# A change to a kernel

A Trainium2 kernel in raw Bass. Each change is traced through the code before it is run; then its result is given, and at the end why.

## The inputs

From the reference program:

~~~python
D_MODEL = 1024
BATCH = 1
SEQ = 512
DEPTH = 1
MEM_LEN = 256
ATT_W = D_MODEL // 2
ATT_HD = 64
ATT_HEADS = ATT_W // ATT_HD
DILATED = ((128, 1), (512, 4), (2048, 16))
BLK = 128
ML_W = D_MODEL // 2
ML_HEADS = 4
ML_HD = ML_W // ML_HEADS
CHUNK = 128
CONV_K = 4
MIX_W = ATT_W + ML_W
SPLITS = [ATT_W, 2 * ATT_W, 3 * ATT_W, 3 * ATT_W + 2 * ML_W, 3 * ATT_W + 3 * ML_W, 3 * ATT_W + 4 * ML_W]
W_IN = 3 * ATT_W + 4 * ML_W + 2 * ML_HEADS
XA_HEADS = 4
XA_HD = D_MODEL // XA_HEADS
D_FF = ((8 * D_MODEL // 3 + 255) // 256) * 256
REL_BUCKETS = 32
REL_MAX_DIST = 2048
ALPHA = (2 * DEPTH) ** 0.25
BETA = (8 * DEPTH) ** -0.25
LN_EPS = 1e-5
NEG = -1e30
kernel_name = 'hymba_dilated_mlstm_macaron_deepnorm'
_drawn_inputs = setup_inputs
def setup_inputs(seed: int = 0) -> dict:
    key = jax.random.key(seed)
    ks = jax.random.split(key, 20)
    f32 = jnp.float32
    nrm = lambda k, shape, scale: jax.random.normal(k, shape, f32) * scale
    return {
        'x': nrm(ks[0], (BATCH, SEQ, D_MODEL), 1.0),
        'mem': nrm(ks[1], (BATCH, MEM_LEN, D_MODEL), 1.0),
        'rel_bias': nrm(ks[2], (REL_BUCKETS, ATT_HEADS), 0.1),
        'ln_g': 1.0 + nrm(ks[3], (DEPTH, 4, D_MODEL), 0.02),
        'ln_b': nrm(ks[4], (DEPTH, 4, D_MODEL), 0.02),
        'ffn_w_gate': nrm(ks[5], (DEPTH, 2, D_MODEL, D_FF), D_MODEL ** -0.5),
        'ffn_w_up': nrm(ks[6], (DEPTH, 2, D_MODEL, D_FF), D_MODEL ** -0.5),
        'ffn_w_down': nrm(ks[7], (DEPTH, 2, D_FF, D_MODEL), BETA * D_FF ** -0.5),
        'w_in': nrm(ks[8], (DEPTH, D_MODEL, W_IN), D_MODEL ** -0.5),
        'conv_w': nrm(ks[9], (DEPTH, CONV_K, 2 * ML_W), CONV_K ** -0.5),
        'conv_b': nrm(ks[10], (DEPTH, 2 * ML_W), 0.02),
        'ig_bias': nrm(ks[11], (DEPTH, ML_HEADS), 0.1),
        'fg_bias': jnp.linspace(3.0, 6.0, ML_HEADS, dtype=f32)[None] + nrm(ks[12], (DEPTH, ML_HEADS), 0.1),
        'ml_norm_g': 1.0 + nrm(ks[13], (DEPTH, ML_W), 0.02),
        'w_out': nrm(ks[14], (DEPTH, MIX_W, D_MODEL), BETA * MIX_W ** -0.5),
        'xq_w': nrm(ks[15], (DEPTH, D_MODEL, D_MODEL), D_MODEL ** -0.5),
        'xkv_w': nrm(ks[16], (DEPTH, D_MODEL, 2 * D_MODEL), D_MODEL ** -0.5),
        'xo_w': nrm(ks[17], (DEPTH, D_MODEL, D_MODEL), BETA * D_MODEL ** -0.5),
    }
def setup_inputs(seed=0):
    import zlib
    import numpy as np
    out = dict(_drawn_inputs(seed))
    spreads = {}
    factors = {'rel_bias': 8.0, 'conv_b': 8.0, 'ig_bias': 8.0, 'ml_norm_g': 8.0}
    for name, (base, spread) in spreads.items():
        noise = np.random.default_rng([zlib.crc32(name.encode()), seed]).standard_normal(out[name].shape)
        drawn = base * np.exp(spread * noise) if base else spread * noise
        out[name] = __import__('jax').numpy.asarray(drawn.astype(out[name].dtype))
    for name, factor in factors.items():
        out[name] = (out[name] * factor).astype(out[name].dtype)
    return out
~~~

## The kernel

This version passes the check below. Parts that the changes do not touch are left out, as marked.

~~~python
import math
from contextlib import ExitStack
import concourse.bass as bass
from concourse import mybir
F32 = mybir.dt.float32
F32R = mybir.dt.float32r
ALU = mybir.AluOpType
ACT = mybir.ActivationFunctionType
AXX = mybir.AxisListType.X
P = 128
LN_EPS = 1e-5
ALPHA = 2 ** 0.25
# ... lines 13 to 15 left out
TAIL = 4
# ... lines 17 to 19 left out
class Steps:
    def __init__(self, eng, sem):
        self.eng, self.sem, self.base, self.k = eng, sem, 0, 0
    def inc(self, ins):
        self.k += 1
        ins.then_inc(self.sem, 1)
    def link(self, ins):
        self.inc(ins)
        self.eng.wait_ge(self.sem, self.base + self.k)
    def enter(self, i, per):
        self.outer = self.base + self.k
        self.base, self.k = self.outer + i * per, 0
    def leave(self, rounds, per):
# ... lines 33 to 39 stand in the diff
    NB = S // P
    MB = mem.shape[1] // P
    FT = FF // P
    AH = rel_bias.shape[1]
    AW = D // 2
    HD = AW // AH
    PAIRS = AH // 2
    MH = ig_bias.shape[1]
    MW = D // 2
    XH = 4
    XSCALE = (D // XH) ** -0.5
    CK = conv_w.shape[1]
    DIST = onehot.shape[1]
    GW = 32 + MH
    NA = AH * NB
    NX = XH * NB
    assert (S, D, MB, MW // MH, KT, HD, CK) == (512, 1024, 2, P, 8, 64, 4)
# ... lines 57 to 83 left out
    with ctx:
        KB = 1024
# ... lines 86 to 89 left out
        def at(name, shape, offset, dt=F32):
            return nc.alloc_sbuf_tensor_at(name, shape, dt, offset=offset)
        def sb(name, shape, dt=F32):
            n = 4
            for s in shape[1:]:
                n *= s
            t = at(name, shape, cursor[0], dt)
            cursor[0] += -(-n // 32) * 32
            assert cursor[0] <= start + size, "SBUF is full"
            return t
        xn = sb("xn", [P, NB, D])
        whi = [sb(f"whi{s}", [P, D], F32R) for s in range(SPL)]
# ... lines 102 to 108 stand in the diff
        ccol = sb("ccol", [P, CK * KT + KT])
        nmax = sb("nmax", [P, NA])
        rsum = sb("rsum", [P, NA])
        rinv = sb("rinv", [P, NA])
        acol = sb("acol", [P, NB, MH])
        emin = sb("emin", [P, NB, MH])
        den = sb("den", [P, NB])
        hst = sb("hst", [P, NB, 6])
        hmv = sb("hmv", [P, MH, NB, 2])
        hrs = sb("hrs", [P, MH, NB])
        xsum = sb("xsum", [P, NB, 2])
        nmean = sb("nmean", [P, NB])
        sqsum = sb("sqsum", [P, NB])
        rstd = sb("rstd", [P, NB])
        eps_col = sb("eps_col", [P, 1])
        gb_at = cursor[0]
        gb = at("gb", [P, 2, D], gb_at)
        craw = [at(f"craw{s}", [P, S + CK - 1], gb_at + s * 2080) for s in range(2)]
        cy = [at(f"cy{s}", [P, S], gb_at + 4160 + s * 2048) for s in range(2)]
        cursor[0] += 4160 + 4096
        hs_at = cursor[0]
        hhi = [at(f"hhi{s}", [P, S], hs_at + s * 4 * KB, F32R) for s in range(SPL)]
        hlo = [at(f"hlo{s}", [P, S], hs_at + s * 4 * KB + 2 * KB, F32R) for s in range(SPL)]
        oh_sb = at("oh_sb", [onehot.shape[0], DIST], hs_at)
        lnm_sb = at("lnm_sb", [AH, DIST], hs_at + 4 * DIST)
        tb_sb = at("tb_sb", [AH, DIST], hs_at + 8 * DIST)
        wg_raw = at("wg_raw", [P, KT, GW], hs_at + 12 * KB)
# ... lines 136 to 141 stand in the diff
        ar = cursor[0]
        XTF = [0, ar + 121 * KB // 2]
        xth = [at("xth0", [P, KT, S], ar, F32R), at("xth1", [P, KT, S], ar + 32 * KB, F32R),
               at("xth2", [P, KT, S], ar, F32R), at("xth3", [P, KT, S], XTF[1], F32R)]
        xtl = [at("xtl0", [P, KT, S], ar + 16 * KB, F32R), at("xtl1", [P, KT, S], ar + 48 * KB, F32R),
               at("xtl2", [P, KT, S], ar + 16 * KB, F32R), at("xtl3", [P, KT, S], XTF[1] + 16 * KB, F32R)]
        hb = [at("h0", [P, FT * S], ar + 32 * KB), at("h1", [P, FT * S], ar)]
        eg = [[at(f"eg0_{s}", [P, S], ar + (76 + 2 * s) * KB) for s in range(3)],
              [at(f"eg1_{s}", [P, S], ar + (44 + 2 * s) * KB) for s in range(3)]]
        mt = [None, at("mt1", [P, KT * S], ar), at("mt2", [P, KT * S], ar + 32 * KB)]
        r_ig, r_f, r_a, r_e, r_one, r_sum = (at(f"gate_row{s}", [MH, S], ar + (2 + 2 * s) * KB) for s in range(6))
        qk = [at(f"qk{s}", [P, S], ar + (16 + 2 * s) * KB) for s in range(4)]
        om = at("om", [P, NB, MW], ar + 24 * KB)
        pt = [at(f"pt{s}", [P, S], ar + (64 + 2 * s) * KB) for s in range(PTS)]
        ob = [at(f"ob{s}", [P, NB, P], ar + (74 + 2 * s if s < 2 else 52 + 2 * s) * KB) for s in range(MH)]
        ew = [at(f"ew{s}", [P, S], ar + (78 + 2 * s) * KB) for s in range(2)]
        vx = at("vx", [P, NB, MH, P + 1], ar + 82 * KB)
        grow = at("grow", [MH, S], ar + 82 * KB + NB * MH * (P + 1) * 4)
        wg_hi = at("wg_hi", [P, KT, GW], ar + 82 * KB + NB * MH * (P + 1) * 4, F32R)
        wg_lo = at("wg_lo", [P, KT, GW], ar + 82 * KB + NB * MH * (P + 1) * 4 + KT * GW * 4, F32R)
        mth = at("mth", [P, KT, MB * P], ar + 32 * KB, F32R)
        mtl = at("mtl", [P, KT, MB * P], ar + 40 * KB, F32R)
        km = at("km", [P, KT, MB * P], ar + 48 * KB)
        xpt = [at(f"xpt{s}", [P, MB, S], ar + (56 + 4 * s) * KB) for s in range(2)]
        xp = [at(f"xp{s}", [P, MB * P], ar + (64 + s) * KB) for s in range(3)]
        vmem = at("vmem", [P, MB, D], ar + 72 * KB)
        qx = [at(f"qx{s}", [P, S], ar + (80 + 2 * s) * KB) for s in range(4)]
        squares = [at(f"squares{n}", [P, D], ar + (64 if n < 2 else 32) * KB) for n in range(4)]
        centered = [at(f"centered{n}", [P, D], ar + (68 if n < 2 else 36) * KB) for n in range(4)]
        cursor[0] += 185 * KB // 2
        assert cursor[0] <= start + size, (cursor[0], start + size)
        ps = [ctx.enter_context(nc.psum_tensor(f"ps{b}", [P, 512], F32)) for b in range(8)]
        def sem(name):
            return ctx.enter_context(nc.semaphore(name))
# ... lines 176 to 183 left out
        pool_ok = sem("pool_ok")
        pool_step = sem("pool_step")
# ... lines 186 to 200 left out
        xtr_done = sem("xtr_done")
        xhi_done = sem("xhi_done")
        xlo_done = sem("xlo_done")
        brow_ready = sem("brow_ready")
        brow_done = sem("brow_done")
        pj_ev = sem("pj_ev")
        grow_ready = sem("grow_ready")
        f_ready = sem("f_ready")
        ig_done = sem("ig_done")
# ... lines 210 to 215 stand in the diff
        lg_ready = sem("lg_ready")
        lg_done = sem("lg_done")
        nmax_done = sem("nmax_done")
        p_done = sem("p_done")
        tr_done = sem("tr_done")
        pt_done = sem("pt_done")
        pv_done = sem("pv_done")
        o_done = sem("o_done")
        ot_done = sem("ot_done")
        mt_ev = sem("mt_ev")
        conv_y = sem("conv_y")
# ... lines 227 to 233 stand in the diff
        st_done = sem("st_done")
        mpv_done = sem("mpv_done")
        fin1_done = sem("fin1_done")
        hvar_done = sem("hvar_done")
        hr_done = sem("hr_done")
        hn_done = sem("hn_done")
        mtr_done = sem("mtr_done")
        mhi_done = sem("mhi_done")
        mlo_done = sem("mlo_done")
        xv_ev = sem("xv_ev")
        xk_ev = sem("xk_ev")
        xq_ev = sem("xq_ev")
# ... lines 246 to 256 left out
        def _(sp):
# ... lines 258 to 260 left out
            def load(c, src, i=None, rearr=True):
# ... lines 262 to 264 left out
                if len(src.shape) == 3:
                    dst = dst.rearrange("p (k c) -> p k c", k=src.shape[1])
# ... lines 267 to 275 left out
                    for j in range(3):
                        up_tile(j, i)
                up_tile(FT - 1)
                d0 = u0 + 2 * FT
                with sp.Fori(0, (FT - TAIL) // SPL) as i:
                    for j in range(SPL):
                        load(d0 + j, w_down[0, n, bass.ds(j * P + i * (SPL * P), P), :], i)
                for k in range(FT - TAIL, FT):
                    load(d0 + k, w_down[0, n, k * P:(k + 1) * P, :])
# ... lines 285 to 292 stand in the diff
            load(3, cols(w_up[0, 0], P))
            load_x(3)
            ffn(0)
            def rows4(u, c0):
                v = w_in[0, :, c0:c0 + 512].rearrange("(k p) c -> p k c", p=P)
                for t in range(4):
                    load(u + t, v[:, 2 * t:2 * t + 2, :])
            def conv_pair(h):
                load(U_CONV[2 * h], cols(w_in[0], 3 * AW + h * P))
# ... lines 302 to 312 left out
            for t in range(KT):
                load(U_XK + t, cols(xkv_w[0], t * P))
            for k in range(KT):
                load(U_WO + k, w_out[0, k * P:(k + 1) * P, :])
            for k in range(KT):
                load(U_XV + k, xkv_w[0, k * P:(k + 1) * P, D:2 * D])
            for t in range(KT):
                load(U_XQ + t, cols(xq_w[0], t * P))
            for k in range(KT):
                load(U_XO + k, xo_w[0, k * P:(k + 1) * P, :])
            ffn(1)
            for b in range(NB):
                for h in range(2):
                    c = slice(h * 512, h * 512 + 512)
                    sp.wait_ge(out_ready, 2 * b + h + 1)
                    sp.dma_start(out[0, b * P:(b + 1) * P, c], xn[:, b, c]).then_inc(row_out, 16)
            sp.wait_ge(row_out, 16 * 2 * NB)
# ... lines 330 to 342 stand in the diff
            pool.dma_start(relb[:, :], rel_bias).then_inc(small_in, 16)
            pool.dma_start(lnm_sb[:, :], lnm).then_inc(small_in, 16)
# ... lines 345 to 351 stand in the diff
                               w_in[0, :, c:c + MH].rearrange("(k p) c -> p k c", p=P)).then_inc(small_in, 16)
            nc.gpsimd.memset(vx[:, :, :, :], 1.0).then_inc(pool_ok, 1)
            def load_gb(n):
                pool.dma_start(gb[:, 0, :], ln_g[0, n].partition_broadcast(P)).then_inc(gb_in, 16)
                pool.dma_start(gb[:, 1, :], ln_b[0, n].partition_broadcast(P)).then_inc(gb_in, 16)
            load_gb(0)
            pool.wait_ge(brow_done, 1)
            pool.dma_start(bias_rows, tb_sb[:, :].unsqueeze(1).to_broadcast([AH, P, DIST])).then_inc(scr_out, 16)
            pool.wait_ge(scr_out, 16)
            pool.wait_ge(unit_used, U_VA)
            for h in range(AH):
                if h >= 2:
# ... lines 364 to 369 stand in the diff
                for j in range(NB):
                    pool.wait_ge(e_done, NB * h + j + 1)
                    blk = ew[j % 2][:, 0:P]
                    nc.gpsimd.affine_select(out=blk, in_=blk, compare_op=ALU.is_ge, fill=0.0, base=0,
                                            pattern=[[1, P]], channel_multiplier=-1).then_inc(em_done, 1)
                if h == 2:
                    pool.wait_ge(conv_out, 2 * MH)
                    load_gb(1)
            for n in (2, 3):
# ... lines 379 to 381 left out
        def _(pe):
            mm = nc.tensor.matmul
            def need(u, i=None):
                pe.wait_ge(lo_done, lin(u + 1, SPL, i))
            def three(dst, lh, ll, rh, rl, start, stop):
                mm(dst, lh, rh, start=start, stop=False)
                mm(dst, lh, rl, start=False, stop=False)
                return mm(dst, ll, rh, start=False, stop=stop)
# ... lines 390 to 396 left out
            def transpose_rows(n, b):
# ... lines 398 to 401 left out
                for k in range(KT):
                    last = nc.tensor.transpose(ps[2 * b + k // 4][:, (k % 4) * P:(k % 4 + 1) * P],
                                               xn[:, b, k * P:(k + 1) * P], ident[:, :])
# ... lines 405 to 431 left out
            def product(n, k, b, start, stop, halves=(0, 1)):
                u0, nk, h0 = DOWN[n]
                u, s = u0 + k, (h0 + k) % SPL
                for half in halves:
                    c = slice(half * 512, half * 512 + 512)
                    last = three(ps[2 * b + half][:, :], hhi[s][:, b * P:(b + 1) * P],
                                 hlo[s][:, b * P:(b + 1) * P], whi[u % SPL][:, c], wlo[u % SPL][:, c],
                                 start, stop)
                return last
            def need_both(n, k, i=None):
                need(DOWN[n][0] + k, i)
                pe.wait_ge(hlo_done, lin(DOWN[n][2] + k + 1, SPL, i))
            def open_block(n, b, k0=0, k1=TAIL, used=False):
                for k in range(k0, k1):
                    if b == 3:
                        need_both(n, k)
                    last = product(n, k, b, k == 0, False)
                    if used:
                        last.then_inc(unit_used, 1)
            def down(n, order, first):
                nk = DOWN[n][1]
                def k_tile(k, i=None):
                    need_both(n, k, i)
                    opening = k == 0 and i is None
                    for b in order:
                        if opening:
                            first(b)
                        last = product(n, k, b, opening, False)
# ... lines 460 to 466 left out
                else:
                    for b in order:
                        first(b)
                        open_block(n, b, used=b == order[-1])
                for b in range(NB):
                    for half in range(2):
                        end = b == NB - 1 and half == 1
                        for k in range(nk - TAIL, nk):
                            if b == 0 and half == 0:
                                need_both(n, k)
                            last = product(n, k, b, False, k == nk - 1, (half,))
# ... lines 478 to 491 left out
                                     whi[s][:, kk * 512:(kk + 1) * 512], wlo[s][:, kk * 512:(kk + 1) * 512],
                                     k == 0, k == KT - 1)
                    if b == NB - 1:
                        last.then_inc(unit_used, 1)
                if b < NB - 1:
                    last.then_inc(grp_done, 1)
            def bias_rows_and_conv_columns():
                pe.wait_ge(small_in, 16 * 10)
                mm(ps[6][0:AH, :], relb[:, :], oh_sb[:, 0:512], start=True, stop=True)
# ... lines 501 to 509 stand in the diff
            xh, xl = xth[1], xtl[1]
            for b in range(NB):
                if b in (1, 2):
                    transpose_rows(1, b + 1)
                pe.wait_ge(xlo_done, NB + b + 1)
                rows_block(U_VA, b, ps[2 * b][:, :], xh, xl)
            pe.wait_ge(wg_done, 1)
            for k in range(KT):
                last = three(ps[1][0:GW, :], wg_hi[:, k, :], wg_lo[:, k, :], xh[:, k, :], xl[:, k, :], k == 0, k == KT - 1)
# ... lines 519 to 526 left out
            def gate_columns():
                pe.wait_ge(rows_done, 1)
                for c in range(NB):
                    nc.tensor.transpose(ps[5][:, c * MH:(c + 1) * MH], r_a[:, c * P:(c + 1) * P], ident[0:MH, 0:MH])
                    last = nc.tensor.transpose(ps[5][:, 16 + c * MH:16 + (c + 1) * MH], r_f[:, c * P:(c + 1) * P],
                                               ident[0:MH, 0:MH])
                last.then_inc(gcol_ready, 1)
            def logits(n):
# ... lines 535 to 540 left out
                if n >= 2:
                    pe.wait_ge(lg_done, n - 1)
                rows = slice((h % 2) * HD, (h % 2) * HD + HD)
                mm(ps[n % 2][:, 0:(i + 1) * P], qk[(2 * p) % 4][rows, i * P:(i + 1) * P],
                   qk[(2 * p + 1) % 4][rows, 0:(i + 1) * P], start=True, stop=True).then_inc(lg_ready, 1)
            def transpose_p(n):
                pe.wait_ge(p_done, n + 1)
                if n >= 2:
                    pe.wait_ge(pt_done, n - 1)
                if n >= 11 and n % 8 == 3:
                    pe.wait_ge(mt_ev, (n - 11) // 8 + 1)
                for j in range(n % NB + 1):
                    last = nc.tensor.transpose(ps[2 + n % 2][:, j * P:(j + 1) * P],
                                               lg[n % 3][:, j * P:(j + 1) * P], ident[:, :])
                last.then_inc(tr_done, 1)
            def values(n):
                h, i = divmod(n, NB)
                pe.wait_ge(pt_done, n + 1)
# ... lines 559 to 563 left out
                for j in range(i + 1):
                    last = mm(ps[4 + n % 2][:, 0:HD], pt[n % PTS][:, j * P:(j + 1) * P],
                              va[:, j, h * HD:(h + 1) * HD], start=j == 0, stop=j == i)
                last.then_inc(pv_done, 1)
            def transpose_o(t):
                if t < PAIRS:
                    pe.wait_ge(o_done, 2 * NB * (t + 1))
                    pe.wait_ge(pt_done, min(8 * t + 10, NA))
# ... lines 572 to 576 left out
                for i in range(NB):
                    last = nc.tensor.transpose(ps[3][:, i * P:(i + 1) * P], o[:, i, :], ident[:, :])
                last.then_inc(ot_done, 1)
            def attention(n):
                if 2 <= n < NA + 2:
                    transpose_p(n - 2)
                if n < NA and n % 8:
                    logits(n)
                if 3 <= n < NA + 3:
                    values(n - 3)
                if n < NA and n % 8 == 0:
                    logits(n)
            for n in range(NA):
# ... lines 590 to 603 left out
            for b in range(3):
                attention(NA + b)
# ... lines 606 to 608 left out
            def kq(h, j):
                s = NB * h + j
                if j == 0:
                    pe.wait_ge(conv_out, 2 * h + 2)
                if s < 2:
                    pe.wait_ge(lg_done, NA)
                else:
                    pe.wait_ge(st_done, s - 1)
                mm(ps[j % 2][:, 0:S - j * P], qk[(2 * h + 1) % 4][:, j * P:(j + 1) * P],
                   qk[(2 * h) % 4][:, j * P:S], start=True, stop=True).then_inc(kq_done, 1)
            def numerators(h):
                pe.wait_ge(st_done, NB * (h + 1))
                if h == 0:
                    pe.wait_ge(pj_ev, G_VM + NB)
                    pe.wait_ge(pool_ok, 3)
                    pe.wait_ge(o_done, NA)
                else:
                    pe.wait_ge(fin1_done, h)
                for i in range(NB):
                    c = 256 * (i % 2)
                    for j in range(i + 1):
                        slot = (NA + NB * h + j) % PTS
# ... lines 631 to 642 stand in the diff
                    pe.wait_ge(pj_ev, G_C2 + 4)
                else:
                    pe.wait_ge(mlo_done, b)
                for k in range(KT):
                    last = nc.tensor.transpose(ps[6 + k // 4][:, (k % 4) * P:(k % 4 + 1) * P],
                                               memn[:, b, k * P:(k + 1) * P], ident[:, :])
                last.then_inc(mtr_done, 1)
            def mem_key(t):
                if t == 0:
                    pe.wait_ge(mlo_done, MB)
                elif t >= 2:
                    pe.wait_ge(xk_ev, t - 1)
# ... lines 655 to 661 stand in the diff
                    project(U_C1, G_C1)
                elif h == 1:
                    project(U_C2, G_C2)
                elif h == 2:
                    project(U_C2 + 3, G_C2 + 3)
                else:
                    for t in range(3):
                        mem_key(t)
                kq(h, 2)
                kq(h, 3)
# ... lines 672 to 674 left out
                elif h == 1:
                    project(U_C2 + 1, G_C2 + 1)
                elif h == 2:
# ... lines 678 to 684 left out
                elif h == 1:
                    project(U_C2 + 2, G_C2 + 2)
                elif h == 2:
                    transpose_mem(1)
            mem_key(4)
            for h in range(MH - 1):
                mem_key(5 + h)
                transpose_o(PAIRS + h)
            def first(b):
                if b == 3:
                    pe.wait_ge(xk_ev, KT)
                elif b == 0:
                    pe.wait_ge(st_done, NB * MH)
                elif b == 2:
                    transpose_o(KT - 1)
                    pe.wait_ge(fin1_done, MH)
# ... lines 701 to 716 left out
            def query(t, k0=0, k1=KT):
                if k0 == 0:
                    if t >= 2:
                        pe.wait_ge(xq_ev, t - 1)
# ... lines 721 to 725 left out
            for n in range(NX + 4):
                if 2 <= n < NX + 2:
                    m = n - 2
                    pe.wait_ge(xp_done, m + 1)
                    if m >= 2:
                        pe.wait_ge(xt_ev, m - 1)
                    for b in range(MB):
                        last = nc.tensor.transpose(ps[2 + m % 2][:, b * P:(b + 1) * P],
                                                   xp[m % 3][:, b * P:(b + 1) * P], ident[:, :])
# ... lines 735 to 740 stand in the diff
                        pe.wait_ge(xq_ev, 2 * h + 2)
                    if n == 0:
                        pe.wait_ge(xv_ev, 2 * MB)
                    if n >= 2:
                        pe.wait_ge(xe_done, n - 1)
                    for c in range(2):
                        last = mm(ps[n % 2][:, 0:MB * P], qx[(2 * h + c) % 4][:, i * P:(i + 1) * P],
                                  km[:, 2 * h + c, :], start=c == 0, stop=c == 1)
                    last.then_inc(xl_ready, 1)
                if n >= 6 and (n - 6) % NB < 2:
                    h, c = divmod(n - 6, NB)
                    if c == 0:
                        pe.wait_ge(xt_ev, NB * (h + 1))
                    if h:
                        pe.wait_ge(mt_ev, KT + 2 * h - 1 + c)
                    for b in range(MB):
                        last = mm(ps[4 + c][:, :], vmem[:, b, (2 * h + c) * P:(2 * h + c + 1) * P],
                                  xpt[h % 2][:, b, :], start=b == 0, stop=b == MB - 1)
                    last.then_inc(xo_ready, 1)
                if n < NX - NB:
                    if n % NB:
# ... lines 762 to 769 stand in the diff
                elif n == NX + 1:
                    open_block(2, 0, 2, 4)
            down(2, (1, 2), lambda b: pe.wait_ge(*{1: (xt_ev, NX), 2: (mt_ev, 2 * KT)}[b]))
            ffn_up(1)
            down(3, (3, 1, 2, 0), lambda b: pe.wait_ge(h_done, {3: 1, 1: 2 * FT - 2, 2: 2 * FT - 1, 0: 2 * FT}[b]))
        @block.scalar
        def _(act):
            step = Steps(act, a_step)
            def fn(*a, **k):
                return nc.scalar.activation(*a, **k)
            def split(c, i=None):
# ... lines 781 to 785 left out
                fn(whi[c % SPL][:, :], raw[c % RAW][:, :], ACT.Copy).then_inc(hi_done, 1)
            def split_act(n, k, src, i=None):
# ... lines 788 to 790 left out
                fn(hhi[(h0 + k) % SPL][:, :], src, ACT.Copy).then_inc(hhi_done, 1)
            def x_hi(n, b):
                act.wait_ge(xtr_done, NB * n + b + 1)
                for h in range(2):
                    fn(xth[n][:, 4 * h:4 * h + 4, b * P:(b + 1) * P],
                       ps[2 * b + h][:, :].rearrange("p (k c) -> p k c", k=4), ACT.Copy).then_inc(xhi_done, 1)
            def inv_std(n, b):
                act.wait_ge(mean_done, NB * n + b + 1)
                step.link(fn(squares[n][:, :], xn[:, b, :], ACT.Square, bias=nmean[:, b:b + 1],
                             accum_out=sqsum[:, b:b + 1]))
                step.link(fn(rstd[:, b:b + 1], sqsum[:, b:b + 1], ACT.Ln, scale=1.0 / D, bias=eps_col[:, 0:1]))
                fn(rstd[:, b:b + 1], rstd[:, b:b + 1], ACT.Exp, scale=-0.5).then_inc(rstd_done, 1)
            def h_tile(n, k, i=None):
                if i is None:
                    return hb[n][:, k * S:(k + 1) * S]
                return hb[n][:, bass.ds(k * S + i * (SPL * S), S)]
# ... lines 807 to 809 left out
            def split_mt(n, k):
                act.wait_ge(mt_ev, KT * (n - 1) + k + 1)
                split_act(n, k, mt[n][:, k * S:(k + 1) * S])
            def ffn_up(n):
                u0 = U_FFN[n]
                act.preload_act_table_set("exp_and_others")
                def tile(f, i=None):
# ... lines 817 to 820 left out
                    fn(eg[n][f % 3][:, :], ps[2 * (f % 3)][:, :], ACT.Tanh, scale=0.5).then_inc(eg_ready, 1)
# ... lines 822 to 824 left out
                if n == 0:
                    act.wait_ge(small_in, 16 * 10)
                    fn(wg_hi[:, :, :], wg_raw[:, :, :], ACT.Copy).then_inc(wg_hi_done, 1)
# ... lines 828 to 852 left out
            def tail(n):
# ... lines 854 to 857 left out
                inv_std(n, 1)
                if n < 3:
                    x_hi(n + 1, 0)
                inv_std(n, 2)
                if n < 3:
                    x_hi(n + 1, 1)
                split(ut + AHEAD + 2)
                split(ut + AHEAD + 3)
                inv_std(n, 3)
# ... lines 867 to 874 stand in the diff
            x_hi(0, 2)
            x_hi(0, 3)
            ffn_up(0)
            ffn_down(0)
            def evacuate(g, dst, ready, value, func=ACT.Copy, scale=1.0, bank=None):
                act.wait_ge(ready, value)
                src = ps[6 + g % 2 if bank is None else bank][:, :]
                if len(dst.shape) == 3:
                    src = src.rearrange("p (h c) -> p h c", h=dst.shape[1])
                fn(dst, src, func, scale=scale).then_inc(pj_ev, 1)
# ... lines 885 to 891 left out
            x_hi(1, 3)
# ... lines 893 to 897 left out
            fn(r_f[:, :], ps[1][32:GW, :], ACT.Copy).then_inc(f_ready, 1)
# ... lines 899 to 904 left out
            def conv_tanh(t):
                act.wait_ge(conv_y, t + 1)
                fn(craw[t % 2][:, CK - 1:], cy[t % 2][:, :], ACT.Tanh, scale=0.5).then_inc(conv_tanh_done, 1)
# ... lines 908 to 910 left out
            step.link(fn(r_e[:, :], r_e[:, :], ACT.Exp, scale=-1.0))
            fn(r_e[:, :], r_e[:, :], ACT.Ln, bias=1.0).then_inc(flog_done, 1)
# ... lines 913 to 915 left out
            def exp_min():
                act.wait_ge(gcol_ready, 1)
                act.wait_ge(acol_done, 1)
                fn(emin[:, :, :], ps[5][:, 16:32].rearrange("p (b c) -> p b c", b=NB), ACT.Exp)\
                    .then_inc(emin_done, 1)
            def probs(n):
                w = (n % NB + 1) * P
                act.wait_ge(nmax_done, n + 1)
                fn(lg[n % 3][:, 0:w], lg[n % 3][:, 0:w], ACT.Exp, bias=nmax[:, n:n + 1],
                   accum_out=rsum[:, n:n + 1]).then_inc(p_done, 1)
            def p_copy(n):
# ... lines 927 to 930 left out
                fn(pt[n % PTS][:, 0:w], ps[2 + n % 2][:, 0:w], ACT.Copy).then_inc(pt_done, 1)
            def mt_copy(t):
                act.wait_ge(ot_done, t + 1)
                fn(mt[1][:, t * S:(t + 1) * S], ps[3][:, :], ACT.Copy).then_inc(mt_ev, 1)
            for n in range(NA):
                if n % 4 == 0:
# ... lines 937 to 939 left out
                    elif t >= 2:
# ... lines 941 to 948 left out
                if n % 4 == 2:
                    split(U_QK + 2 + n // 4 + AHEAD)
            conv_tanh(0)
            conv_tile(1)
            p_copy(NA - 2)
            split(U_VM + 4)
            def vm_block(b):
                ready = (grp_done, 3 + b + 1) if b < 3 else (unit_used, U_VM + 4)
                evacuate(G_VM + b, vx[:, b, :, 0:P], *ready)
            def om_block(b):
                ready = (grp_done, 6 + b + 1) if b < 3 else (unit_used, U_OM + 4)
                evacuate(G_OM + b, om[:, b, :], *ready, func=ACT.Tanh, scale=0.5)
            act.wait_ge(pool_ok, 3)
            vm_block(0)
            p_copy(NA - 1)
            split(U_VM + 5)
            vm_block(1)
            conv_tanh(1)
            vm_block(2)
            mt_copy(PAIRS - 1)
            split(U_VM + 6)
            split(U_VM + 7)
# ... lines 971 to 983 stand in the diff
                step.link(fn(hrs[:, h0:h1, :], hmv[:, h0:h1, :, 1], ACT.Ln, bias=eps_col[:, 0:1]))
                fn(hrs[:, h0:h1, :], hrs[:, h0:h1, :], ACT.Exp, scale=-0.5).then_inc(hr_done, 1)
            def mem_hi(b):
                act.wait_ge(mtr_done, b + 1)
                for h in range(2):
                    fn(mth[:, 4 * h:4 * h + 4, b * P:(b + 1) * P],
                       ps[6 + h][:, :].rearrange("p (k c) -> p k c", k=4), ACT.Copy).then_inc(mhi_done, 1)
            def key_tile(t):
                act.wait_ge(unit_used, U_XK + t + 1)
                fn(km[:, t, :], ps[6 + t % 2][:, 0:MB * P], ACT.Copy).then_inc(xk_ev, 1)
# ... lines 994 to 1041 left out
            head_std(0, MH - 1)
# ... lines 1043 to 1047 left out
            for h in range(MH - 1):
# ... lines 1049 to 1053 left out
            head_std(MH - 1, MH)
            mt_copy(KT - 1)
            mt_down(1)
            for k in range(KT):
                split(U_XV + k + AHEAD)
                if k == 4:
                    x_hi(2, 3)
            act.wait_ge(unit_used, U_XV + KT)
            for b in range(MB):
                for h in range(2):
                    fn(vmem[:, b, h * 512:(h + 1) * 512], ps[2 * b + h][:, :], ACT.Copy).then_inc(xv_ev, 1)
            def query(t):
                act.wait_ge(unit_used, U_XQ + t + 1)
                fn(qx[t % 4][:, :], ps[6 + t % 2][:, :], ACT.Copy, scale=XSCALE).then_inc(xq_ev, 1)
# ... lines 1068 to 1071 left out
            for n in range(NX + 5):
                if n % 2 == 0 and 2 <= n <= 12:
                    query(1 + n // 2)
                if 2 <= n < NX + 2:
# ... lines 1076 to 1079 left out
                    fn(xpt[h % 2][:, :, i * P:(i + 1) * P],
                       ps[2 + n % 2][:, 0:MB * P].rearrange("p (b c) -> p b c", b=MB), ACT.Copy).then_inc(xt_ev, 1)
                if n < NX:
# ... lines 1083 to 1085 left out
                    fn(xp[n % 3][:, :], ps[n % 2][:, 0:MB * P], ACT.Exp, bias=nmax[:, n:n + 1],
# ... lines 1087 to 1089 left out
                if n >= 7 and (n - 7) % NB < 2:
# ... lines 1091 to 1093 left out
                    fn(mt[2][:, t * S:(t + 1) * S], ps[4 + c][:, :], ACT.Copy).then_inc(mt_ev, 1)
# ... lines 1095 to 1097 left out
            x_hi(3, 3)
# ... lines 1099 to 1101 left out
        def _(dve):
# ... lines 1103 to 1115 left out
            def x_lo(n, b):
                for h in range(2):
                    dve.wait_ge(xhi_done, 2 * (NB * n + b) + h + 1)
                    blk = (slice(None), slice(4 * h, 4 * h + 4), slice(b * P, (b + 1) * P))
                    last = v.tensor_tensor(xtl[n][blk], ps[2 * b + h][:, :].rearrange("p (k c) -> p k c", k=4),
                                           xth[n][blk].bitcast(F32), ALU.subtract)
                last.then_inc(xlo_done, 1)
            def norm(n, b):
# ... lines 1124 to 1131 left out
                dve.wait_ge(v_step, step.base + step.k)
# ... lines 1133 to 1147 left out
            def split_h(n, k, i=None):
                src = hb[n][:, k * S:(k + 1) * S] if i is None else hb[n][:, bass.ds(k * S + i * (SPL * S), S)]
                split_act(3 * n, k, src, i)
            def split_mt(n, k):
                split_act(n, k, mt[n][:, k * S:(k + 1) * S])
            def ffn_up(n):
                u0 = U_FFN[n]
                def tile(f, i=None):
# ... lines 1156 to 1162 left out
                    dst = hb[n][:, f * S:(f + 1) * S] if i is None else hb[n][:, bass.ds(f * S + i * (3 * S), S)]
# ... lines 1164 to 1200 left out
            def tail(n):
# ... lines 1202 to 1205 left out
                norm(n, 1)
                if n < 3:
                    x_lo(n + 1, 0)
                norm(n, 2)
                if n < 3:
                    x_lo(n + 1, 1)
                split(ut + AHEAD + 2)
                split(ut + AHEAD + 3)
                norm(n, 3)
                if n < 3:
# ... lines 1216 to 1223 stand in the diff
            x_lo(0, 2)
            x_lo(0, 3)
            ffn_up(0)
            ffn_down(0)
            split(U_VA + 4)
            split(U_VA + 5)
            x_lo(1, 3)
            split(U_VA + 6)
            split(U_VA + 7)
# ... lines 1233 to 1240 left out
            v.tensor_scalar(r_ig[:, :], ps[1][0:MH, :], gbias[:, 0:1], None, ALU.add).then_inc(ig_done, 1)
# ... lines 1242 to 1247 left out
            step.link(v.tensor_tensor_scan(grow[:, :], r_a[:, :], r_a[:, :], 0.0, ALU.max, ALU.max))
            v.scalar_tensor_tensor(out=r_f[:, :], in0=r_sum[:, :], scalar=-1.0, in1=grow[:, :],
                                   op0=ALU.mult, op1=ALU.subtract).then_inc(rows_done, 1)
            split(U_QK + 5)
            def logits(n):
# ... lines 1253 to 1259 left out
                v.scalar_tensor_tensor(out=lg[n % 3][:, 0:w], in0=ps[n % 2][:, 0:w], scalar=HD ** -0.5,
                                       in1=wb[h % 2][:, S - w:S], op0=ALU.mult, op1=ALU.add).then_inc(lg_done, 1)
                dve.wait_ge(lg_done, n + 1)
# ... lines 1263 to 1272 left out
            def conv(t):
                c = t // 2 + MH * (t % 2)
                y, r = cy[t % 2], craw[t % 2]
                dve.wait_ge(pj_ev, G_CONV[t] + 1)
                step.link(v.tensor_scalar(y[:, :], r[:, 0:S], ccol[:, c:c + 1],
                                          ccol[:, CK * KT + c:CK * KT + c + 1], ALU.mult, ALU.add))
                for j in range(1, CK):
                    last = v.scalar_tensor_tensor(out=y[:, :], in0=r[:, j:j + S], scalar=ccol[:, KT * j + c:KT * j + c + 1],
# ... lines 1281 to 1291 left out
            for n in range(NA):
# ... lines 1293 to 1303 left out
            divide(NA - 3)
# ... lines 1305 to 1307 left out
            divide(NA - 2)
            split(U_VM + 5)
            divide(NA - 1)
# ... lines 1311 to 1316 left out
            def weigh(h, j):
                s = NB * h + j
                w = S - j * P
                dve.wait_ge(kq_done, s + 1)
                dve.wait_ge(em_done, s + 1)
                if s < PTS:
                    dve.wait_ge(pv_done, NA + s - PTS + 1)
                else:
                    dve.wait_ge(mpv_done, (s - PTS) // NB + 1)
                v.scalar_tensor_tensor(out=pt[(NA + s) % PTS][:, 0:w], in0=ps[j % 2][:, 0:w], scalar=float(P) ** -0.5 / 4,
                                       in1=ew[j % 2][:, 0:w], op0=ALU.mult, op1=ALU.mult).then_inc(st_done, 1)
            def gated(h):
# ... lines 1329 to 1338 left out
                dve.wait_ge(v_step, step.k + step.base)
                for c in range(2):
                    step.inc(v.tensor_tensor(den[:, 2 * c:2 * c + 2], num[c], den[:, 2 * c:2 * c + 2], ALU.max))
                dve.wait_ge(v_step, step.k + step.base)
# ... lines 1343 to 1353 left out
                dve.wait_ge(v_step, step.k + step.base)
# ... lines 1355 to 1357 left out
                dve.wait_ge(v_step, step.k + step.base)
# ... lines 1359 to 1363 left out
            def head_norm(h):
                o = ob[h]
                dve.wait_ge(v_step, step.k + step.base)
                dve.wait_ge(hr_done, 1 if h < MH - 1 else 2)
# ... lines 1368 to 1370 left out
                dve.wait_ge(v_step, step.k + step.base)
# ... lines 1372 to 1429 left out
            for h in range(MH - 1):
# ... lines 1431 to 1433 left out
            gated(MH - 1)
            split_mt(1, 0)
            split_mt(1, 1)
            for h in range(MH - 1):
# ... lines 1438 to 1440 left out
            head_norm(MH - 1)
            mt_down(1)
            for k in range(KT):
                split(U_XV + k + AHEAD)
                if k == 4:
                    x_lo(2, 3)
# ... lines 1447 to 1457 left out
            for n in range(NX + 1):
                if n % NB and n < NX:
# ... lines 1460 to 1462 left out
                if n % NB == 0 and n < NX:
# ... lines 1464 to 1469 left out
            x_lo(3, 3)
            ffn_up(1)
            ffn_down(1)
def key_distance_tables(seq, buckets, max_dist, heads):
# ... lines 1474 to 1480 left out
    onehot = (np.arange(buckets)[:, None] == bucket[None, :]).astype(np.float32)
    count = np.zeros(d.shape)
    for window, dilation in ((128, 1), (512, 4), (2048, 16)):
        count += (d >= 0) & (d % dilation == 0) & (d // dilation <= window // dilation)
    row = np.where(count > 0, np.log(np.maximum(count, 1)), -1e30).astype(np.float32)
    return onehot, np.ascontiguousarray(np.broadcast_to(row, (heads, d.size)))
_INS = ['x', 'mem', 'rel_bias', 'ln_g', 'ln_b', 'ffn_w_gate', 'ffn_w_up', 'ffn_w_down', 'w_in', 'conv_w', 'conv_b',
        'ig_bias', 'fg_bias', 'ml_norm_g', 'w_out', 'xq_w', 'xkv_w', 'xo_w']
def kernel(**inputs):
    import numpy as np
    import concourse.bacc as bacc
    from concourse.bass_utils import run_bass_kernel_spmd
    nc = bacc.Bacc("TRN2", target_bir_lowering=False, num_devices=1)
    arrays, args = {}, []
    onehot, lnm = key_distance_tables(inputs['x'].shape[1], inputs['rel_bias'].shape[0], 2048,
                                      inputs['rel_bias'].shape[1])
    named = [(n, np.ascontiguousarray(inputs[n])) for n in _INS] + [('onehot', onehot), ('lnm', lnm)]
    for name, a in named:
# ... lines 1499 to 1504 stand in the diff
    return r.results[0]["out"]
~~~

## The check

Each version is built for the chip and then run in the instruction-level simulator with its race detector on. The run must end, and the outputs must be finite and agree with the reference within bounds. A version can fail by a data race, a semaphore race, a deadlock, NaN or inf, wrong values, a read of memory that it has not written, or a refusal by the build. The simulator fills memory that was never written with NaN and refuses most reads of bytes that still belong to an earlier tile.

## Change 1, to the kernel above

~~~diff
--- before.py
+++ after.py
@@ -33,7 +33,7 @@
         assert self.k == per, (self.k, per)
         self.base, self.k = self.outer + rounds * per, 0
 def macaron_layer(nc, x, mem, rel_bias, ln_g, ln_b, w_gate, w_up, w_down, w_in, conv_w, conv_b,
-                  ig_bias, fg_bias, ml_g, w_out, xq_w, xkv_w, xo_w, onehot, lnm, bias_rows, out):
+                  ig_bias, fg_bias, ml_g, w_out, xq_w, xkv_w, xo_w, onehot, lnm, bias_rows, g_rows, out):
     S, D = x.shape[1], x.shape[2]
     FF = w_gate.shape[3]
     KT = D // P
@@ -102,7 +102,6 @@
         wlo = [sb(f"wlo{s}", [P, D], F32R) for s in range(SPL)]
         raw = [sb(f"raw{s}", [P, D]) for s in range(RAW)]
         ident = sb("ident", [P, P])
-        sel = sb("sel", [MH, MH, P])
         mlg = sb("mlg", [P, MW])
         gbias = sb("gbias", [MH, 2])
         relb = sb("relb", [rel_bias.shape[0], AH])
@@ -136,6 +135,7 @@
         crow = at("crow", [CK * KT + KT, P], hs_at + 12 * DIST)
         va = at("va", [P, NB, AW], hs_at)
         memn = at("memn", [P, MB, D], hs_at)
+        gsp = at("gsp", [P, MH, S], hs_at + 8 * KB)
         wb = [at(f"wb{s}", [P, S], hs_at + (8 + 2 * s) * KB) for s in range(2)]
         lg = [at(f"lg{s}", [P, S], hs_at + (18 + 2 * s) * KB) for s in range(3)]
         cursor[0] += 24 * KB
@@ -210,6 +210,8 @@
         fabs_done = sem("fabs_done")
         flog_done = sem("flog_done")
         rows_done = sem("rows_done")
+        g_out = sem("g_out")
+        gsp_in = sem("gsp_in")
         gcol_ready = sem("gcol_ready")
         acol_done = sem("acol_done")
         emin_done = sem("emin_done")
@@ -227,7 +229,6 @@
         conv_tanh_done = sem("conv_tanh_done")
         conv_out = sem("conv_out")
         om_done = sem("om_done")
-        gb_ready = sem("gb_ready")
         e_done = sem("e_done")
         em_done = sem("em_done")
         kq_done = sem("kq_done")
@@ -285,8 +286,8 @@
             def load_x(b):
                 sp.dma_start(xn[:, b, :], x[0, b * P:(b + 1) * P, :]).then_inc(x_in[b], 16)
             load_x(0)
+            load_x(1)
             load(0, cols(w_gate[0, 0], 0))
-            load_x(1)
             load(1, cols(w_up[0, 0], 0))
             load(2, cols(w_gate[0, 0], P))
             load_x(2)
@@ -330,13 +331,10 @@
         @block.gpsimd
         def _(pool):
             nc.gpsimd.memset(ident[:, :], 0.0).then_inc(pool_step, 1)
-            nc.gpsimd.memset(sel[:, :, :], 0.0).then_inc(pool_step, 1)
             nc.gpsimd.memset(wg_raw[:, :, :], 0.0).then_inc(pool_step, 1)
-            pool.wait_ge(pool_step, 2)
+            pool.wait_ge(pool_step, 1)
             nc.gpsimd.affine_select(out=ident[:, :], in_=ident[:, :], compare_op=ALU.not_equal, fill=1.0,
                                     base=0, pattern=[[-1, P]], channel_multiplier=1).then_inc(pool_ok, 1)
-            nc.gpsimd.affine_select(out=sel[:, :, :], in_=sel[:, :, :], compare_op=ALU.not_equal, fill=1.0,
-                                    base=0, pattern=[[-1, MH], [0, P]], channel_multiplier=1).then_inc(pool_ok, 1)
             pool.dma_start(crow[0:CK * KT, :], conv_w[0].rearrange("j (c p) -> (j c) p", p=P)).then_inc(small_in, 16)
             pool.dma_start(crow[CK * KT:, :], conv_b[0].rearrange("(c p) -> c p", p=P)).then_inc(small_in, 16)
             pool.dma_start(oh_sb[:, :], onehot).then_inc(small_in, 16)
@@ -345,7 +343,7 @@
             pool.dma_start(gbias[:, 0:1], ig_bias.rearrange("a h -> h a")).then_inc(small_in, 16)
             pool.dma_start(gbias[:, 1:2], fg_bias.rearrange("a h -> h a")).then_inc(small_in, 16)
             pool.dma_start(mlg[:, :], ml_g[0].partition_broadcast(P)).then_inc(small_in, 16)
-            pool.wait_ge(pool_step, 3)
+            pool.wait_ge(pool_step, 2)
             for g in range(2):
                 c = 3 * AW + 4 * MW + g * MH
                 pool.dma_start(wg_raw[:, :, 32 * g:32 * g + MH],
@@ -364,6 +362,12 @@
                     pool.wait_ge(lg_done, NB * (h - 1))
                 src = bass.AP(bias_rows.tensor, h * P * DIST + P - 1, [[DIST - 1, P], [1, S]])
                 pool.dma_start(wb[h % 2][:, :], src).then_inc(wb_in[h % 2], 16)
+                if h == 0:
+                    pool.wait_ge(rows_done, 1)
+                    pool.dma_start(g_rows, grow[:, :]).then_inc(g_out, 16)
+            pool.wait_ge(g_out, 16)
+            pool.wait_ge(lg_done, NA)
+            pool.dma_start(gsp[:, :, :], g_rows.partition_broadcast(P)).then_inc(gsp_in, 16)
             pool.wait_ge(pv_done, NA)
             pool.dma_start(memn[:, :, :], mem[0].rearrange("(b p) d -> p b d", p=P)).then_inc(mem_in, 16)
             for h in range(MH):
@@ -501,9 +505,14 @@
                 mm(ps[7][0:AH, 0:DIST - 512], relb[:, :], oh_sb[:, 512:DIST], start=True, stop=True)
                 nc.tensor.transpose(ps[7][:, 256:256 + CK * KT + KT], crow[:, :],
                                     ident[0:CK * KT + KT, 0:CK * KT + KT]).then_inc(brow_ready, 1)
-            pe.wait_ge(pool_ok, 2)
+            def warm(count):
+                for _ in range(count):
+                    mm(ps[7][:, 0:P], ident[:, :], ident[:, :], start=True, stop=True)
+            pe.wait_ge(pool_ok, 1)
+            warm(6)
             transpose_rows(0, 0)
             transpose_rows(0, 1)
+            warm(8)
             ffn_up(0)
             down(0, (3, 1, 2, 0), lambda b: pe.wait_ge(*{3: (brow_done, 1), 1: (h_done, FT - 2), 2: (h_done, FT - 1),
                                                          0: (h_done, FT)}[b]))
@@ -631,12 +640,6 @@
                         last = mm(ps[4 + i // 2][:, c:c + P + 1], pt[slot][:, (i - j) * P:(i - j + 1) * P],
                                   vx[:, j, h, :], start=j == 0, stop=j == i)
                 last.then_inc(mpv_done, 1)
-            def spread_g(h):
-                if h == 0:
-                    pe.wait_ge(pt_done, NA)
-                else:
-                    pe.wait_ge(e_done, NB * h)
-                mm(ps[2][:, :], sel[:, h, :], grow[:, :], start=True, stop=True).then_inc(gb_ready, 1)
             def transpose_mem(b):
                 if b == 0:
                     pe.wait_ge(mem_in, 16)
@@ -655,7 +658,6 @@
                 need(U_XK + t)
                 cols_part(U_XK + t, ps[6 + t % 2][:, 0:MB * P], mth, mtl, 0, KT)
             for h in range(MH):
-                spread_g(h)
                 kq(h, 0)
                 kq(h, 1)
                 if h == 0:
@@ -735,6 +737,10 @@
                     last.then_inc(xt_done, 1)
                 if n < NX - NB and n % NB == 0:
                     query(2 + n // 2, 0, 4)
+                elif n == NX - NB:
+                    need_both(2, 0)
+                    pe.wait_ge(xq_ev, KT - 1)
+                    product(2, 0, 3, True, False, (0,))
                 if n < NX:
                     h, i = divmod(n, NB)
                     if i == 0:
@@ -762,8 +768,9 @@
                         query(2 + n // 2, 4 * (n % 2), 4 * (n % 2) + 4)
                 elif n < NX:
                     if n == NX - NB:
-                        pe.wait_ge(xq_ev, KT)
-                    open_block(2, 3, n - NX + NB, n - NX + NB + 1)
+                        product(2, 0, 3, True, False, (1,))
+                    else:
+                        open_block(2, 3, n - NX + NB, n - NX + NB + 1)
                 elif n == NX:
                     pe.wait_ge(xe_done, NX)
                     open_block(2, 0, 0, 2)
@@ -867,8 +874,8 @@
                 if n < 3:
                     x_hi(n + 1, 2)
             x_hi(0, 0)
+            x_hi(0, 1)
             split(0)
-            x_hi(0, 1)
             split(1)
             split(2)
             split(3)
@@ -971,13 +978,12 @@
             vm_block(3)
             def weights(h, j):
                 s = NB * h + j
-                if j == 0:
-                    act.wait_ge(gb_ready, h + 1)
                 if s == 0:
+                    act.wait_ge(gsp_in, 16)
                     act.wait_ge(acol_done, 1)
                 if s >= 2:
                     act.wait_ge(st_done, s - 1)
-                fn(ew[j % 2][:, 0:S - j * P], ps[2][:, j * P:S], ACT.Exp, scale=-1.0,
+                fn(ew[j % 2][:, 0:S - j * P], gsp[:, h, j * P:S], ACT.Exp, scale=-1.0,
                    bias=acol[:, j, h:h + 1]).then_inc(e_done, 1)
             def head_std(h0, h1):
                 act.wait_ge(hvar_done, h1)
@@ -1216,8 +1222,8 @@
                     x_lo(n + 1, 2)
             step.link(v.memset(eps_col[:, :], LN_EPS))
             x_lo(0, 0)
+            x_lo(0, 1)
             split(0)
-            x_lo(0, 1)
             split(1)
             split(2)
             split(3)
@@ -1499,6 +1505,7 @@
         arrays[f"in_{name}"] = a
         args.append(nc.dram_tensor(f"in_{name}", a.shape, mybir.dt.from_np(a.dtype), kind="ExternalInput").ap())
     args.append(nc.dram_tensor("bias_rows", (lnm.shape[0], P, lnm.shape[1]), F32).ap())
+    args.append(nc.dram_tensor("g_rows", (inputs['ig_bias'].shape[1], inputs['x'].shape[1]), F32).ap())
     args.append(nc.dram_tensor("out", inputs['x'].shape, F32, kind="ExternalOutput").ap())
     macaron_layer(nc, *args)
     r = run_bass_kernel_spmd(nc, [arrays], core_ids=[0])
~~~

### Trace

1. The hunks in order.
   - Signature: adds `g_rows`, a DRAM argument.
   - SBUF: `sel` is removed, `gsp` [P, MH, S] is placed at `hs_at + 8 * KB`.
   - Semaphores: `g_out` and `gsp_in` come, `gb_ready` goes.
   - sync: `load_x(1)` moves ahead of `load(0, ...)`.
   - gpsimd, start: the memset and affine_select of `sel` go; `pool_step` waits become 1 and 2.
   - gpsimd, loop: a DMA `grow` to `g_rows` at h == 0, then `g_rows` broadcast into `gsp` after `lg_done` NA.
   - tensor, start: `pool_ok` wait becomes 1; `warm(6)` and `warm(8)` write bank 7.
   - tensor: `spread_g` (bank 2) and its calls go.
   - tensor, cross attention: the opening product of block 3 at n = 12 is cut into two halves (banks 6, 7), with `xq_ev` waits altered.
   - scalar and vector: `x_hi(0, 1)` / `x_lo(0, 1)` move ahead of `split(0)`.
   - scalar: `weights` reads `gsp` instead of `ps[2]`.
   - host: the `g_rows` DRAM tensor, (4, 512) fp32.

2. Arguments and space. `g_rows` sits between `bias_rows` and `out` in both the signature and the `args` list. `sel` was 4*128*4 = 2048 bytes and is removed, so the cursor falls. `gsp` takes 4*512*4 = 8192 bytes, hs_at + 8 KB to hs_at + 16 KB, inside the 24 KB region. `lg` starts at 18 KB and `memn` (2*1024*4 = 8 KB) ends at 8 KB. No overlap with either.

3. Load order. `load_x(1)` increments its own `x_in[1]`, so it cannot be confused with the tile loads. On tensor both `transpose_rows(0, 0)` and `(0, 1)` precede `ffn_up(0)`, so `x_hi(0, 1)` waiting for `xtr_done` 2 needs no split. `x_lo(0, 1)` waits on `xhi_done` 4, which scalar now delivers before `split(0)`. No cycle.

4. `pool_step`. The increments are ident memset (1) and `wg_raw` memset (2). Wait 1 guards the affine_select on `ident`; wait 2 guards the DMAs into `wg_raw`. Could the `wg_raw` memset meet the wait for 1 first? Each Q7 core takes its queue in strict order, per the Trainium skill's TensorE page, and an instruction completes only when all eight cores are done, per its GPSIMD page; the second therefore cannot be complete before the first. Value 1 means `ident` is zeroed.

5. `pool_ok`. Increments before the change: affine_select on `ident` (1), affine_select on `sel` (2), `nc.gpsimd.memset(vx[:, :, :, :], 1.0).then_inc(pool_ok, 1)` (3). After it: `ident` (1), `vx` (2). The tensor start wait was lowered from 2 to 1, which suits `ident`. Which other waits use the semaphore?
   - Scalar, before `vm_block(0)`: `act.wait_ge(pool_ok, 3)`.
   - Tensor, `numerators(0)`: `pe.wait_ge(pool_ok, 3)`.
   Both lie outside every hunk and stay at 3. Is there a third increment anywhere? The rest of the gpsimd block is printed: small DMAs on `small_in`, `load_gb` on `gb_in`, `scr_out`, `wb_in`, `g_out`, `gsp_in`, `mem_in`, and the affine_select on `em_done`. Only lines 379 to 381 are missing, the body of `for n in (2, 3)` and the header of the next block. They follow the loop that waits `e_done` up to 16, and `e_done` comes from `weights`, which scalar issues only after its `pool_ok` wait. So even an increment there could not release it. The constant 3 also equals exactly the three printed increments of the passing code. The semaphore stops at 2.

6. What stops. Scalar reaches `act.wait_ge(pool_ok, 3)` after `split(U_VM + 4)` and waits for ever. `p_copy(NA - 1)` follows it on the same queue, so `pt_done` ends at 15. Tensor `values(15)` waits `pt_done` 16 and stops. Then `pv_done` never reaches 16, and gpsimd holds at `pool.wait_ge(pv_done, NA)`. Vector starves behind the missing splits and values. The run cannot end.

7. Does anything fail before that point? `warm` first: it reads `ident` after `pool_ok` 1 and writes `ps[7][:, 0:P]`, 128 fp32 columns in one bank, never read under that content. `transpose_rows(0, 3)`, when it comes, writes banks 6 and 7 from the same engine; the Trainium skill's TensorE page says matmuls start and complete in program order. No other engine touches bank 7 before those transposes signal.

8. `grow` to `g_rows`. `grow` is written by `step.link(v.tensor_tensor_scan(grow...` and the linked wait precedes the instruction incrementing `rows_done`. gpsimd waits `rows_done` 1, so the source is complete. Does holding gpsimd there close a cycle? At h == 0 the DMA into `wb[0]` is issued already, and vector issues the `rows_done` instruction before its first attention logits, so it does not need `wb[1]`. Closed.

9. `g_rows` to `gsp`. `pool.wait_ge(g_out, 16)` is the full count, so the DRAM rows have landed, as the DMA page requires for dependent transfers. The overwritten bytes include `wb[0]` and `wb[1]` (8 to 12 KB), whose last reader is vector logits 15; `pool.wait_ge(lg_done, NA)` closes it. `wg_raw` at 12 KB was consumed for the gate projection, earlier than the gate rows that every logit follows. The lines of its low part are left out; the printed tensor wait `wg_done` precedes the projection feeding `ps[1]`. The `hhi`/`hlo` tiles of the first down projection were read by tensor before `unit_used` U_VA, which gpsimd awaited earlier. No race shown.

10. `weights` reads `gsp[:, h, j * P:S]`, matching [P, 512 - 128j], after `gsp_in` 16. The old bank 2 use and its `pt_done` / `e_done` waits vanish together with the write they protected. `ew` reuse stays under `st_done` s - 1. This is beyond the stall anyway.

11. Cross attention at n = 12: half 0 writes bank 6, last read by scalar query 6, covered by `xq_ev` 7. Half 1 writes bank 7 after the `i == 0` wait `xq_ev` 2*3 + 2 = 8, covering query 7. For n = 13 to 15 `open_block` takes k = 1 to 3. Both halves of k = 0 are started once. Sound, but never reached.

12. Ranking. The new DMA path, the warm-up matmuls and the split product close. Removing the `sel` affine_select took one `pool_ok` increment, while two waits still ask for 3. That stall occurs on every schedule, and nothing printed fails before it. The forecast is a hang at scalar's wait ahead of `vm_block(0)`.

Verdict before the run: it deadlocks (chance of passing: 2 in 100).

### Result

The version deadlocked.

~~~text
DeadlockException: Deadlock detected!
simulate(): machine quiescent with 11 timeline(s) still parked — deadlock:
  The program has branches, so an instruction said to be still to come may never run.
  Core 0: ACT is stuck at I-5636 (EventSemaphore, just before kernel.py:786): pool_ok (Sem114) is 2 and must be >= 3. Everything found on this core that adds to it has run; PL I-643 (Memset, kernel.py:351) is the last in program order.
  Core 0: SP is stuck at I-364 (DMACopy, kernel.py:268): lo_done (Sem117) is 85 and must be >= 86. DVE I-7099 (TensorTensor, kernel.py:1115) would add 1, but DVE is stuck at it; 72 more instructions would add to it.
  Core 0: DVE is stuck at I-7099 (TensorTensor, kernel.py:1115): hi_done (Sem116) is 85 and must be >= 86. ACT I-5643 (Activation, kernel.py:786) would add 1, but comes 5 instructions after I-5636, where ACT is stuck; 72 more instructions would add to it.
  Core 0: PE is stuck at I-2560 (EventSemaphore, just before kernel.py:574): pt_done (Sem153) is 31 and must be >= 32. ACT I-5640 (Activation, kernel.py:
~~~

## Trying a fix

Step 5 found this fault. The message's ACT line has `pool_ok` at 2, needing 3, with the `vx` memset last to add. That matches removing the `sel` increment. Both printed waits for 3, in scalar and in `numerators(0)`, must ask for 2, the count that includes `vx`.

~~~diff
--- before.py
+++ after.py
@@ -630,5 +630,5 @@
                 if h == 0:
                     pe.wait_ge(pj_ev, G_VM + NB)
-                    pe.wait_ge(pool_ok, 3)
+                    pe.wait_ge(pool_ok, 2)
                     pe.wait_ge(o_done, NA)
                 else:
@@ -966,5 +966,5 @@
                 ready = (grp_done, 6 + b + 1) if b < 3 else (unit_used, U_OM + 4)
                 evacuate(G_OM + b, om[:, b, :], *ready, func=ACT.Tanh, scale=0.5)
-            act.wait_ge(pool_ok, 3)
+            act.wait_ge(pool_ok, 2)
             vm_block(0)
             p_copy(NA - 1)
~~~

The two increments left are the `ident` select and the `vx` memset, so a wait for 2 still orders both users after `vx` is filled. No space total changes. The `gsp` path and the split product at n = 12 now run for the first time. Their printed waits close, but when the first `hlo_done` of `need_both(2, 0)` arrives rests on left-out lines, so a small risk of a second fault remains. Chance of passing: 91 in 100.

The patched version passed the check.

The pass confirms that two increments serve both waits, and that the `gsp` path, the warm-up matmuls and the split product run clean with them; no run tested those hunks alone, and the patched version was not run on a chip. The try says that the `gsp` path runs for the first time, which is too wide: the DMA of `grow` at h == 0 already ran in the deadlocked version, because gpsimd waits there before it issues the `wb` loads of the later heads. The reads of `gsp` in `weights` and the split product are what ran for the first time. The patch cures the fault: 2 still means that `vx` is filled. It gives up no overlap and no part of the change. No other printed wait needs mending.

## Why change 1 failed

The rule comes from the code and the message: a `wait_ge` passes only when the increments that have arrived reach its value, so its constant has to follow the increments. Before the change the select on `sel` supplied the increment that both later waits counted; together with the other two it satisfied them.

A chip would hang as well, because no instruction supplies the third increment.

The trace in hindsight. The forecast was right, by the real cause. Step 5 decided it, counting two increments against two waits for 3.

Step 6 is false in "`pt_done` ends at 15", "Tensor `values(15)` waits `pt_done` 16" and "`pv_done` never reaches 16": AH = 8, so NA = 32, and the values are 31, `values(31)` with 32, and 32. Step 9 is false in "vector logits 15": the last is logits 31; the quoted `lg_done` wait still covers it.

The doubt in step 5 about an increment in left-out lines is settled by the message, which names PL I-643 as last. Step 9 leans on left-out lines for `wg_raw`'s low part. The patched version keeps the `gsp` path, the DMA of `grow` at h == 0, the warm-up matmuls and the split product, and the check raised no complaint, which agrees with steps 7 to 11 in finding no second fault there.

To carry over. When a change deletes an instruction that increments a shared counting semaphore, recount the remaining increments and check every wait on that semaphore on all engines, including those outside the diff.
